# Two-layer encoder with differential and latent attention, dense and expert feed-forward

A Trainium2 kernel in raw Bass, and a series of changes to it. Each change is traced through the code, then its result is given.

The sync queue loads fp32 weight tiles of four units into `raw` slots. For each unit the scalar engine copies a rounded part into `w_hi`, the vector engine subtracts to get `w_lo`, and the tensor engine forms three products; `loaded`, `hi_ready`, `lo_ready` and `unit_used` order this ring of six units. Each layer runs twelve attention jobs, then a dense feed-forward block in layer 0 and eight experts in layer 1. For each expert, one-hot `pick` matrices gather up to 128 tokens and scatter the result back, and a second pass under `some_over` serves experts with more tokens. The residual `x` stays in SBUF, and `x_added` counts the finished additions that the norms wait for.

## The inputs

The reference program's inputs, by name, type and shape:

~~~text
x: float32 [1, 256, 1024]
positions: int32 [1, 256]
w_in: float32 [2, 1024, 1952]
w_out: float32 [2, 1024, 1024]
norm_mix: float32 [2, 1024]
norm_ffn: float32 [2, 1024]
da_lambda_q1: float32 [2, 64]
da_lambda_k1: float32 [2, 64]
da_lambda_q2: float32 [2, 64]
da_lambda_k2: float32 [2, 64]
da_subln: float32 [2, 128]
mla_q_norm: float32 [2, 256]
mla_w_uq: float32 [2, 256, 384]
mla_kv_norm: float32 [2, 128]
mla_w_ukv: float32 [2, 128, 768]
ffn_w_gate: float32 [1, 1024, 2816]
ffn_w_up: float32 [1, 1024, 2816]
ffn_w_down: float32 [1, 2816, 1024]
moe_router: float32 [1, 1024, 8]
moe_w_gate: float32 [1, 8, 1024, 3584]
moe_w_up: float32 [1, 8, 1024, 3584]
moe_w_down: float32 [1, 8, 3584, 1024]
norm_final: float32 [1024]
~~~

## The kernel

This version passes the check below. Parts that the changes do not touch are left out, as marked.

~~~python
from contextlib import ExitStack
import numpy as np
import concourse.bass as bass
from concourse import mybir
P = 128
D = 1024
S = 256
TOKS = S // P
KC = D // P
DEPTH = 2
NORM_EPS, SUBLN_EPS = 1e-6, 1e-5
DA_HEADS, DA_DIM, DA_V = 4, 64, 128
DA_COLS = DA_HEADS * 2 * DA_DIM
HALF = DA_DIM // 2
ML_HEADS, NOPE, ROPE, ML_V = 4, 64, 32, 128
ML_QK = NOPE + ROPE
Q_RANK, KV_RANK = 256, 128
ML_Q_COLS = ML_HEADS * ML_QK
KV_HEAD = NOPE + ML_V
KV_COLS = ML_HEADS * KV_HEAD
REST = Q_RANK + KV_RANK + ROPE
IN_COLS = 3 * DA_COLS + REST
FREQS = HALF + ROPE // 2
FF_DENSE, FF_EXPERT = 2816, 3584
EXPERTS = 8
FB = 512
DENSE_STEPS = -(-FF_DENSE // FB)
DENSE_LAST = FF_DENSE - (DENSE_STEPS - 1) * FB
STEPS = FF_EXPERT // FB
UNIT = 1024
TILE_UNITS = 4
SLOTS = 3
MOE_SLOTS = 6
RING = 6
AHEAD = 5
LAYER_UNITS = (4 + 2) * TILE_UNITS
DENSE_UNITS = 2 * TILE_UNITS * DENSE_STEPS + TILE_UNITS * (DENSE_STEPS - 1) + DENSE_LAST // P
DENSE_TILES = 3 * DENSE_STEPS
STEP_UNITS, STEP_TILES = 3 * TILE_UNITS, 3
EXPERT_UNITS, EXPERT_TILES = STEPS * STEP_UNITS, STEPS * STEP_TILES
LAYER_TILES = 6
UNIT0 = (0, LAYER_UNITS + DENSE_UNITS)
TILE0 = (0, LAYER_TILES + DENSE_TILES)
MOE_UNIT, MOE_TILE = UNIT0[1] + LAYER_UNITS, TILE0[1] + LAYER_TILES
DENSE_UNIT, DENSE_TILE = LAYER_UNITS, LAYER_TILES
SHORT_TILE = DENSE_TILE + DENSE_TILES - 1
SHORT_BY = TILE_UNITS - DENSE_LAST // P
PAIR = 2
PAIR_STEPS = (STEPS - 3) // PAIR
assert STEP_UNITS % RING == 0 and STEP_TILES % SLOTS == 0 and PAIR * STEP_TILES % MOE_SLOTS == 0
assert EXPERTS % PAIR == 0 and PAIR * EXPERT_TILES % MOE_SLOTS == 0 and (STEPS - 3) % PAIR == 0
JOBS = 12
DA_JOBS = DA_HEADS * TOKS
JOB_UNITS = {3: 18, 5: 19, 7: 20, 9: 21}
JOB_AHEAD = 22
TWO_PI = 2 * np.pi
_C1 = float(np.float32(np.round(TWO_PI * 2**7) / 2**7))
_C2 = float(np.float32(np.round((TWO_PI - _C1) * 2**19) / 2**19))
_C3 = float(np.float32(TWO_PI - _C1 - _C2))
PI_DOWN = 3.1415925
NORM_PARTS, HEAD_PARTS = 4, 2
LAYER_PARTS = 2 * NORM_PARTS + HEAD_PARTS
IN_TILES = ((3 * DA_COLS, REST), (0, DA_COLS), (DA_COLS, DA_COLS), (2 * DA_COLS, DA_COLS))
def parts_before(norm):
    return norm // 2 * LAYER_PARTS + norm % 2 * (NORM_PARTS + HEAD_PARTS)
def lambda_init(layer):
    return 0.8 - 0.6 * float(np.exp(-0.3 * layer))
def rope_freqs():
    f = [1.0 / (np.float32(10000.0) ** (np.arange(0, d, 2, dtype=np.float32) / np.float32(d))) for d in (DA_DIM, ROPE)]
    return np.concatenate(f).astype(np.float32)[None, :]
class Place:
    group, slots, tile0, earlier = 1, SLOTS, 0, 0
    def __init__(self, unit, tile, e=None, fb=None):
        self.unit, self.tile, self.e, self.fb = unit, tile, e, fb
    def at(self, unit, tile, e=None, fb=None):
        return Place(unit, tile, e, fb)
    def plus(self, units, tiles):
        return self.at(self.unit + units, self.tile + tiles, self.e, self.fb)
    def turn(self, fb):
        return self.at(self.unit, self.tile, self.e, fb)
    def _dyn(self, n, per_expert, per_step):
        for reg, per in ((self.e, per_expert), (self.fb, per_step)):
            if reg is not None:
                n = reg * (per * self.group) + n
        return n
    def used(self, i):
        return self._dyn(self.unit + i + 1, EXPERT_UNITS, STEP_UNITS)
    def ring(self, i):
        return (self.unit + i) % RING
    def slot(self, j):
        return (self.tile + j - self.tile0) % self.slots
    def loaded(self, j):
        loads = (self.tile + j - self.tile0) // self.slots + 1 + (self.earlier if self.slot(j) < SLOTS else 0)
        n = 16 * loads
        for reg, tiles in ((self.e, EXPERT_TILES), (self.fb, STEP_TILES)):
            if reg is not None:
                n = reg * (16 * self.group * tiles // self.slots) + n
        return n
    def freed(self, j):
# ... lines 100 to 102 left out
        elif t >= SLOTS and t < self.tile0 + SLOTS:
            t -= SLOTS
        else:
            return None
        short = SHORT_BY if t >= SHORT_TILE else 0
        return self._dyn(TILE_UNITS * (t + 1) - short, EXPERT_UNITS, STEP_UNITS)
class ExpertPlace(Place):
    group, slots, tile0, earlier = PAIR, MOE_SLOTS, MOE_TILE, MOE_TILE // SLOTS
    def at(self, unit, tile, e=None, fb=None):
        return ExpertPlace(unit, tile, e, fb)
def encoder(nc, x_in, positions, w_in, w_out, norm_mix, norm_ffn, lq1, lk1, lq2, lk2, da_subln, mla_q_norm, mla_w_uq,
# ... lines 114 to 116 left out
    ALU, ACT, AX = mybir.AluOpType, mybir.ActivationFunctionType, mybir.AxisListType
    with ExitStack() as ctx:
        def sb(name, shape, dt=F32):
            return ctx.enter_context(nc.sbuf_tensor(name, shape, dt))
        def sem(name):
            return ctx.enter_context(nc.semaphore(name))
        TILE = TILE_UNITS * UNIT
# ... lines 124 to 139 left out
        ARENA = 15232
        arena = sb("arena", [P, ARENA])
        used_cols = [0]
        def cut(cols):
            a = used_cols[0]
            used_cols[0] = a + cols
            assert used_cols[0] <= ARENA
            return arena[:, a:a + cols]
        def view(ap, pattern, **sizes):
            return ap.rearrange(pattern, **sizes)
# ... lines 150 to 172 left out
        MOE_AT = 2 * TILE
# ... lines 174 to 176 left out
        MOE_END = MOE_AT + 2 * FB
# ... lines 178 to 233 left out
        psum = ctx.enter_context(nc.psum_tensor("psum", [P, 8, 512], F32))
# ... lines 235 to 275 left out
        GATHER_BANKS = (3, 4, 7, 1)
        SCATTER_BANKS = (3, 4, 7, 6)
# ... lines 278 to 289 left out
        def cols_of(step, moe):
            return DENSE_LAST if not moe and step == DENSE_STEPS - 1 else FB
        block = ctx.enter_context(nc.Block())
        @block.sync
        def _(sp):
# ... lines 295 to 303 left out
            def load_gain(k):
                if k >= 2:
                    sp.wait_ge(h_ready, parts_before(k - 2) + NORM_PARTS)
                sp.dma_start(gain[k % 2][:, :], gains_v[k].to_broadcast([P, D])).then_inc(gain_loaded[k % 2], 16)
# ... lines 308 to 352 left out
            attention(1)
            def experts(unit0, tile0):
                def head(e, place):
                    tiles = [mgate_v[e, :, :, 0:FB], mup_v[e, :, :, 0:FB]]
                    for i in range(2):
                        tiles += [mgate_v[e, :, :, (i + 1) * FB:(i + 2) * FB], mup_v[e, :, :, (i + 1) * FB:(i + 2) * FB],
                                  mdown_v[e, i]]
                    for j, src in enumerate(tiles):
                        if place.tile + j == MOE_TILE + 3 and place.e is None:
                            sp.wait_ge(o_ready, DEPTH * JOBS)
                        if place.tile + j == MOE_TILE + 5 and place.e is None:
                            sp.wait_ge(h_split, TOKS)
                        load(place, j, src)
                def rest_of(e, place):
                    with sp.Fori(0, PAIR_STEPS) as i:
                        step = place.plus(8 + 2 * STEP_UNITS, 2 + 2 * STEP_TILES).turn(i)
                        for n in range(PAIR):
                            at = bass.ds((i * PAIR + (3 + n)) * FB, FB)
                            load(step, n * STEP_TILES, mgate_v[e, :, :, at])
                            load(step, n * STEP_TILES + 1, mup_v[e, :, :, at])
                            load(step, n * STEP_TILES + 2, mdown_v[e, i * PAIR + (2 + n)])
                    load(place.plus(EXPERT_UNITS - 4, EXPERT_TILES - 1), 0, mdown_v[e, STEPS - 1])
                head(0, ExpertPlace(unit0, tile0))
                if unit0 == MOE_UNIT:
                    load_gain(4)
                def pair(p, reg, more):
                    place = ExpertPlace(unit0, tile0, e=reg)
                    if reg is None:
                        place = place.plus(p * PAIR * EXPERT_UNITS, p * PAIR * EXPERT_TILES)
                    rest_of(p * PAIR, place)
                    head(p * PAIR + 1, place.plus(EXPERT_UNITS, EXPERT_TILES))
                    rest_of(p * PAIR + 1, place.plus(EXPERT_UNITS, EXPERT_TILES))
                    if more:
                        head(p * PAIR + 2, place.plus(PAIR * EXPERT_UNITS, PAIR * EXPERT_TILES))
                with sp.Fori(0, EXPERTS // PAIR - 1) as p:
                    pair(p, p, True)
                pair(EXPERTS // PAIR - 1, None, False)
# ... lines 390 to 399 left out
        def _(pool):
            pool.memset(ident[:, :], 0.0).then_inc(iotas, 1)
            pool.memset(before[:, :], 1.0).then_inc(iotas, 1)
            pool.memset(ones[:, :], 1.0).then_inc(consts, 1)
            pool.memset(eps_t[:, 0:1], NORM_EPS).then_inc(consts, 1)
            pool.memset(eps_t[:, 1:2], SUBLN_EPS).then_inc(consts, 1)
            pool.wait_ge(iotas, 2)
            pool.affine_select(out=ident[:, :], in_=ident[:, :], compare_op=ALU.not_equal, fill=1.0, base=0,
                               pattern=[[-1, P]], channel_multiplier=1).then_inc(consts, 1)
            pool.affine_select(out=before[:, :], in_=before[:, :], compare_op=ALU.is_gt, fill=0.0, base=0,
                               pattern=[[1, P]], channel_multiplier=-1).then_inc(consts, 1)
            pool.iota(slot_no[:, :], pattern=[[1, P]], base=0, channel_multiplier=0,
                      allow_small_or_imprecise_dtypes=True).then_inc(consts, 1)
            pool.iota(expert_no[:, :, :], pattern=[[0, TOKS], [1, EXPERTS]], base=-EXPERTS, channel_multiplier=0,
                      allow_small_or_imprecise_dtypes=True).then_inc(consts, 1)
        CONSTS = 7
        @block.scalar
        def _(sc):
            steps = [0]
            def chain(ins):
                steps[0] += 1
                ins.then_inc(astep, 1)
                sc.wait_ge(astep, steps[0])
            def high(place, units, cols=FB):
                for i in units:
                    if i % TILE_UNITS == 0:
                        sc.wait_ge(loaded[place.slot(i // TILE_UNITS)], place.loaded(i // TILE_UNITS))
                    if place.unit + i >= RING:
                        sc.wait_ge(unit_used, place.used(i - RING))
                    src = raw[place.slot(i // TILE_UNITS)][:, i % TILE_UNITS * UNIT:(i % TILE_UNITS + 1) * UNIT]
                    dst = w_hi[place.ring(i)][:, :]
                    if cols < FB:
                        src = src.rearrange("p (c n) -> p c n", c=2)[:, :, 0:cols]
                        dst = dst.rearrange("p (c n) -> p c n", c=2)[:, :, 0:cols]
                    sc.activation(dst, src, ACT.Copy).then_inc(hi_ready, 1)
            def norm(k):
                if k:
                    sc.wait_ge(x_added, {1: 2, 2: 3, 3: 6, 4: 7}[k])
                else:
                    sc.wait_ge(x_loaded[0], 16)
                chain(sc.activation(h[:, 0, :], x[:, 0, :], ACT.Square, scale=D ** -0.5, accum_out=mean_sq[:, 0:1]))
                if k == 0:
                    sc.wait_ge(consts, CONSTS)
                sc.wait_ge(sq_ready, k + 1)
                sc.activation(norm_sd[:, :], mean_sq[:, :], ACT.Sqrt, bias=eps_t[:, 0:1]).then_inc(sd_ready, 1)
            def root_table():
                chain(sc.activation(junk[:, 0:1], eps_t[:, 0:1], ACT.Sqrt))
            def turn(k, first_bank):
                for g in range(4):
                    sc.wait_ge(turned, 4 * k + g + 1)
                    t, c = g % 2, 4 * (g // 2)
                    sc.activation(hT_hi[:, c:c + 4, t * P:(t + 1) * P],
                                  bank[first_bank + g].rearrange("p (c t) -> p c t", c=4), ACT.Copy).then_inc(tT_hi, 1)
            def heads_of(b, heads=ML_HEADS):
                return b[:, 0:ML_Q_COLS].rearrange("p (h c) -> p h c", c=ML_QK)
            def attention(l):
                place = Place(UNIT0[l], TILE0[l])
                high(place, range(AHEAD, 7))
                sc.wait_ge(unit_used, place.used(3))
                for t in range(TOKS):
# ... lines 460 to 488 left out
                    sc.wait_ge(da_turned, 4 * l + g + 1)
                    sc.activation(qT_da[:, 2 * g:2 * g + 2, :], bank[g].rearrange("p (h t) -> p h t", h=2),
                                  ACT.Copy, scale=DA_DIM ** -0.5).then_inc(da_qT, 1)
                for g in range(2):
                    sc.wait_ge(ml_turned, 4 * l + g + 1)
                    sc.activation(qT_ml[0:ML_QK, 2 * g:2 * g + 2, :], bank[2 + g][0:ML_QK, :].rearrange("p (h t) -> p h t", h=2),
                                  ACT.Copy, scale=ML_QK ** -0.5).then_inc(ml_qT, 1)
                base = JOBS * l
                for i in range(JOBS + 3):
                    if i in JOB_UNITS:
                        high(place, [JOB_UNITS[i]])
                    j = i
                    if j < JOBS:
                        sc.wait_ge(max_ready, base + j + 1)
                        if j >= 2:
                            sc.wait_ge(probs_turned, base + j - 1)
                        for c in range(2):
                            ins = sc.activation(probs[j % 2][:, c, :], scores[j % 2][:, c, :], ACT.Exp,
                                                bias=neg_max[:, j, c:c + 1], accum_out=row_sum[:, j, c:c + 1])
                        ins.then_inc(probs_ready, 1)
                    j = i - 2
                    if 0 <= j < JOBS:
                        n = S if j < DA_JOBS else 2 * S
                        sc.wait_ge(probs_turned, base + j + 1)
                        if j >= 2:
# ... lines 514 to 516 left out
                    if 0 <= j < DA_JOBS:
                        sc.wait_ge(o_ready, base + j + 1)
                        t, hd = j % 2, j // 2
                        ins = sc.activation(o_squares[:, j, :], h[:, t, hd * P:(hd + 1) * P], ACT.Square, scale=DA_V ** -0.5,
                                            accum_out=o_sq[:, t, hd:hd + 1])
                        if j == DA_JOBS - 1:
                            chain(ins)
                            sc.activation(o_sd[:, :, :], o_sq[:, :, :], ACT.Sqrt, bias=eps_t[:, 1:2]).then_inc(o_sd_ready, 1)
                turn(3 * l + 1, 0)
                high(place, range(JOB_AHEAD, 24))
                nxt = (Place, ExpertPlace)[l](UNIT0[l] + LAYER_UNITS, TILE0[l] + LAYER_TILES)
                high(nxt, range(AHEAD))
                norm(2 * l + 1)
                turn(3 * l + 2, 0)
            def silu_of(step, fb_count, toks, cols):
                sc.wait_ge(unit_used, step.used(3))
                if not (isinstance(fb_count, int) and fb_count == 1):
                    sc.wait_ge(act_ready, fb_count - 1)
                for t in range(toks):
                    ins = sc.activation(silu[toks][:, t, 0:cols], bank[t][:, 0:cols], ACT.Silu)
                ins.then_inc(silu_ready, 1)
            def act_hi(count, toks, banks, chunks):
                for t in range(toks):
                    sc.wait_ge(act_turned, count + t + 1)
                    sc.activation(aT_hi[:, 0:chunks, t * P:(t + 1) * P],
                                  bank[banks[t]][:, 0:chunks * P].rearrange("p (c t) -> p c t", c=chunks),
                                  ACT.Copy).then_inc(aT_hi_ready, 1)
# ... lines 544 to 554 left out
            attention(0)
            high(Place(DENSE_UNIT, DENSE_TILE), range(AHEAD, 8))
            silu_of(Place(DENSE_UNIT, DENSE_TILE), 1, TOKS, FB)
            with sc.Fori(0, DENSE_STEPS - 2) as i:
                step = Place(DENSE_UNIT + 8, DENSE_TILE + 2, fb=i)
                high(step, range(0, AHEAD))
                act_hi(i * TOKS, TOKS, (2, 3), FB // P)
                high(step, range(AHEAD, 9))
                silu_of(step, i + 2, TOKS, FB)
                high(step, range(9, 12))
            last = Place(DENSE_UNIT + 8 + STEP_UNITS * (DENSE_STEPS - 2), DENSE_TILE + 2 + STEP_TILES * (DENSE_STEPS - 2))
            high(last, range(0, AHEAD), DENSE_LAST)
            act_hi((DENSE_STEPS - 2) * TOKS, TOKS, (2, 3), FB // P)
            high(last, range(AHEAD, 8), DENSE_LAST)
            high(last, [8])
            silu_of(last, DENSE_STEPS, TOKS, DENSE_LAST)
            high(last, range(9, 12 + DENSE_LAST // P))
            root_table()
            act_hi((DENSE_STEPS - 1) * TOKS, TOKS, (2, 3), DENSE_LAST // P)
            high(Place(UNIT0[1], TILE0[1]), range(4), REST)
            high(Place(UNIT0[1], TILE0[1]), [4])
            norm(2)
            turn(3, 4)
            attention(1)
            sc.wait_ge(routed_ps, 1)
            for t in range(TOKS):
                sc.activation(h_hi[:, t, :], h[:, t, :], ACT.Copy).then_inc(h_hi_ready, 1)
            sc.wait_ge(router_d, 1)
            sc.activation(rs["e"][:, :], rs["d"][:, :], ACT.Exp).then_inc(router_exp, 1)
            def experts(unit0, tile0, fb0, tok0, e0):
                def gather_out(e):
                    for g in range(4):
                        sc.wait_ge(gathered, (e + e0) * 4 + g + 1)
                        dst = (g_hi, g_lo)[g // 2]
                        sc.activation(dst[:, g % 2 * 4:g % 2 * 4 + 4, :], bank[GATHER_BANKS[g]].rearrange("p (c t) -> p c t", c=4),
                                      ACT.Copy).then_inc(g_ready, 1)
                def y_out(nxt):
                    sc.wait_ge(unit_used, nxt.used(-1))
                    for half in range(2):
                        sc.activation(y_hi[:, half * 512:(half + 1) * 512], bank[5 + half], ACT.Copy,
                                      scale=slot_gate[:, 0:1]).then_inc(y_hi_ready, 1)
                def step0(e, place, units):
                    high(place, units)
                    silu_of(place, e * STEPS + (fb0 + 1), 1, FB)
                def steps(e, place):
                    def step_of(step, n):
                        high(step, range(0, AHEAD))
                        act_hi(e * STEPS + n + (tok0 - 1), 1, (2,), FB // P)
                        high(step, range(AHEAD, 9))
                        silu_of(step, e * STEPS + n + (fb0 + 1), 1, FB)
                        high(step, range(9, 12))
                    step = place.plus(8, 2)
                    high(step, range(3))
                    sc.wait_ge(pick_turned, e + (e0 + 1))
                    sc.activation(slot_gate[:, :], bank[5][:, S:S + 1], ACT.Copy)
                    sc.activation(pickT[:, :, :], bank[5][:, 0:S].rearrange("p (t s) -> p t s", t=TOKS),
                                  ACT.Copy).then_inc(pickT_ready, 1)
                    high(step, range(3, 9))
                    silu_of(step, e * STEPS + (fb0 + 2), 1, FB)
                    act_hi(e * STEPS + tok0, 1, (2,), FB // P)
                    high(step, range(9, 12))
                    step_of(step.plus(STEP_UNITS, STEP_TILES), 2)
# ... lines 617 to 621 left out
                    high(tail, range(2))
                    act_hi(e * STEPS + (tok0 + STEPS - 1), 1, (2,), FB // P)
                    high(tail, [2])
                def change(e, nxt):
                    gather_out(e + 1)
                    high(nxt, range(-1, 3))
                    y_out(nxt)
                    step0(e + 1, nxt, range(3, 8))
                def pair(p, place, more):
                    for n in range(PAIR):
                        here, nxt = place.plus(n * EXPERT_UNITS, n * EXPERT_TILES), place.plus((n + 1) * EXPERT_UNITS, (n + 1) * EXPERT_TILES)
                        steps(p * PAIR + n, here)
                        if more or n < PAIR - 1:
                            change(p * PAIR + n, nxt)
                        else:
                            high(nxt, [-1])
                            if e0 == 0:
                                root_table()
                            y_out(nxt)
                first = ExpertPlace(unit0, tile0)
                if e0:
                    high(first, range(AHEAD))
                gather_out(0)
                step0(0, first, range(AHEAD, 8))
                with sc.Fori(0, EXPERTS // PAIR - 1) as p:
                    pair(p, ExpertPlace(unit0, tile0, e=p), True)
                p = EXPERTS // PAIR - 1
                pair(p, first.plus(p * PAIR * EXPERT_UNITS, p * PAIR * EXPERT_TILES), False)
            experts(MOE_UNIT, MOE_TILE, DENSE_STEPS, DENSE_STEPS * TOKS, 0)
            sc.wait_ge(flag_ready, 1)
            some_over = sc.value_load(over_i[0:1, 0:1], min_val=0, max_val=1)
            with sc.If(some_over == 1):
                experts(MOE_UNIT + EXPERTS * EXPERT_UNITS, MOE_TILE + EXPERTS * EXPERT_TILES,
                        DENSE_STEPS + EXPERTS * STEPS, DENSE_STEPS * TOKS + EXPERTS * STEPS, EXPERTS)
                sc.wait_ge(x_added, 8)
            norm(4)
        @block.vector
        def _(ve):
            steps_done = [0]
            def chain(ins):
                steps_done[0] += 1
                ins.then_inc(vstep, 1)
                ve.wait_ge(vstep, steps_done[0])
            def low(place, units, cols=FB):
                for i in units:
                    ve.wait_ge(hi_ready, place.used(i))
                    src = raw[place.slot(i // TILE_UNITS)][:, i % TILE_UNITS * UNIT:(i % TILE_UNITS + 1) * UNIT]
                    hi, lo = w_hi[place.ring(i)][:, :].bitcast(F32), w_lo[place.ring(i)][:, :]
                    if cols < FB:
                        src, hi, lo = (a.rearrange("p (c n) -> p c n", c=2)[:, :, 0:cols] for a in (src, hi, lo))
                    ve.tensor_tensor(lo, src, hi, ALU.subtract).then_inc(lo_ready, 1)
            def norm(k):
                if k == 0:
                    ve.wait_ge(x_loaded[1], 16)
                elif k < 4:
                    ve.wait_ge(x_added, {1: 2, 2: 4, 3: 6}[k])
                ve.tensor_tensor_reduce(h[:, 1, :], x[:, 1, :], x[:, 1, :], 1.0 / D, 0.0, ALU.mult, ALU.add,
                                        mean_sq[:, 1:2]).then_inc(sq_ready, 1)
                ve.wait_ge(sd_ready, k + 1)
                chain(ve.reciprocal(norm_r[:, :], norm_sd[:, :]))
                ve.wait_ge(gain_loaded[k % 2], 16 * (k // 2 + 1))
                if k == 0:
                    ve.wait_ge(x_loaded[0], 16)
                for g in range(4):
                    t, half = (g % 2, g // 2) if k < 4 else (g // 2, g % 2)
                    part = slice(half * 512, (half + 1) * 512)
                    ve.scalar_tensor_tensor(out=h[:, t, part], in0=x[:, t, part], scalar=norm_r[:, t:t + 1],
                                            in1=gain[k % 2][:, part], op0=ALU.mult, op1=ALU.mult).then_inc(h_ready, 1)
            def turn(k, first_bank):
                for g in range(4):
                    ve.wait_ge(tT_hi, 4 * k + g + 1)
                    t, c = g % 2, 4 * (g // 2)
                    at = (slice(None), slice(c, c + 4), slice(t * P, (t + 1) * P))
                    ve.tensor_tensor(hT_lo[at], bank[first_bank + g].rearrange("p (c t) -> p c t", c=4),
                                     hT_hi[at].bitcast(F32), ALU.subtract).then_inc(tT_lo, 1)
# ... lines 697 to 716 left out
            def attention(l):
                place = Place(UNIT0[l], TILE0[l])
                low(place, range(AHEAD, 7))
                if l == 0:
                    tables()
# ... lines 722 to 758 left out
                    ve.wait_ge(da_turned, 4 * l + 3 + g)
                    ve.tensor_copy(kT_da[:, 2 * g:2 * g + 2, :],
                                   bank[6 + g].rearrange("p (h t) -> p h t", h=2)).then_inc(da_kT, 1)
                for g in range(2):
                    ve.wait_ge(ml_turned, 4 * l + 3 + g)
                    ve.tensor_copy(kT_ml[0:ML_QK, 2 * g:2 * g + 2, :],
                                   bank[4 + g][0:ML_QK, :].rearrange("p (h t) -> p h t", h=2)).then_inc(ml_kT, 1)
                base = JOBS * l
                for i in range(JOBS + 4):
                    if i in JOB_UNITS:
                        low(place, [JOB_UNITS[i]])
                    j = i
                    if j < JOBS:
                        ve.wait_ge(scored, base + j + 1)
                        ve.tensor_reduce(neg_max[:, j, :], scores[j % 2], AX.X, ALU.max, negate=True).then_inc(max_ready, 1)
                    j = i - 1
                    if 0 <= j < JOBS:
                        ve.wait_ge(probs_ready, base + j + 1)
                        ins = ve.reciprocal(row_inv[:, j, :], row_sum[:, j, :])
                        if j < DA_JOBS:
# ... lines 779 to 798 left out
                    if 0 <= j < JOBS:
                        ve.wait_ge(pv_ready, base + j + 1)
                        if j < DA_JOBS:
                            t, hd = j % 2, j // 2
                            ins = ve.tensor_scalar(h[:, t, hd * P:(hd + 1) * P], bank[6 + j % 2][:, 0:P],
                                                   row_inv[:, j, 0:1], None, ALU.mult)
                        else:
                            t, pair = j % 2, (j - DA_JOBS) // 2
                            for c in range(2):
                                col = DA_HEADS * DA_V + (2 * pair + c) * P
                                ins = ve.tensor_scalar(h[:, t, col:col + P], bank[6 + j % 2][:, c * P:(c + 1) * P],
                                                       row_inv[:, j, c:c + 1], None, ALU.mult)
                        ins.then_inc(o_ready, 1)
                turn(3 * l + 1, 0)
                low(place, range(JOB_AHEAD, 24))
                nxt = (Place, ExpertPlace)[l](UNIT0[l] + LAYER_UNITS, TILE0[l] + LAYER_TILES)
                low(nxt, [0])
                for n in range(2):
                    ve.wait_ge(unit_used, place.used(19 + 4 * n))
                    for t in range(TOKS):
                        xs = x[:, t, n * 512:(n + 1) * 512]
                        ins = ve.tensor_tensor(xs, xs, bank[4 + 2 * n + t], ALU.add)
                    ins.then_inc(x_added, 1)
                    if n == 0:
                        low(nxt, range(1, AHEAD))
                norm(2 * l + 1)
                turn(3 * l + 2, 0)
# ... lines 826 to 875 left out
            attention(0)
            low(Place(DENSE_UNIT, DENSE_TILE), range(AHEAD, 8))
            multiply(Place(DENSE_UNIT, DENSE_TILE).used(7), 1, TOKS, (2, 3), FB)
            with ve.Fori(0, DENSE_STEPS - 2) as i:
                step = Place(DENSE_UNIT + 8, DENSE_TILE + 2, fb=i)
                low(step, range(0, AHEAD))
                act_lo(i * TOKS, TOKS, (2, 3), FB // P)
                low(step, range(AHEAD, 12))
                multiply(step.used(7), i + 2, TOKS, (2, 3), FB)
            last = Place(DENSE_UNIT + 8 + STEP_UNITS * (DENSE_STEPS - 2), DENSE_TILE + 2 + STEP_TILES * (DENSE_STEPS - 2))
            low(last, range(0, AHEAD), DENSE_LAST)
            act_lo((DENSE_STEPS - 2) * TOKS, TOKS, (2, 3), FB // P)
            low(last, range(AHEAD, 8), DENSE_LAST)
            low(last, range(8, 12))
            multiply(last.used(7), DENSE_STEPS, TOKS, (2, 3), DENSE_LAST)
# ... lines 891 to 894 left out
            for t in range(TOKS):
                if t < TOKS - 1:
                    ve.wait_ge(dense_summed, t + 1)
                else:
                    ve.wait_ge(unit_used, Place(UNIT0[1], TILE0[1]).used(-1))
                for half in range(2):
                    xs = x[:, t, half * 512:(half + 1) * 512]
                    ins = ve.tensor_tensor(xs, xs, bank[4 + 2 * t + half][:, :], ALU.add)
                ins.then_inc(x_added, 1)
            norm(2)
            turn(3, 4)
# ... lines 906 to 908 left out
            def wide(a):
                return a[:, :].unsqueeze(2).to_broadcast(shape)
# ... lines 911 to 930 left out
            ranks = bank[6][:, 0:TOKS * EXPERTS].rearrange("p (t e) -> p t e", t=TOKS)
            chain(ve.tensor_copy(rank[0][:, :, 0:EXPERTS], ranks))
            def gates():
                ve.wait_ge(router_exp, 1)
                chain(ve.tensor_scalar(rs["e1"][:, :], rs["e"][:, :], 1.0, None, ALU.add))
                chain(ve.reciprocal(rs["g1"][:, :], rs["e1"][:, :]))
                chain(ve.tensor_tensor(rs["g2"][:, :], rs["g1"][:, :], rs["e"][:, :], ALU.mult))
                ve.tensor_tensor(rt["w1"][:, :, :], rt["first"][:, :, :], wide(rs["g1"]), ALU.mult)
                chain(ve.tensor_tensor(rt["w2"][:, :, :], rt["second"][:, :, :], wide(rs["g2"]), ALU.mult))
                chain(ve.tensor_tensor(share[:, :, 0:EXPERTS], rt["w1"][:, :, :], rt["w2"][:, :, :], ALU.add))
                ve.tensor_scalar(rank[1][:, :, 0:EXPERTS], ranks, -float(P), None, ALU.add)
                chain(ve.tensor_reduce(most[:, :], bank[6][:, TOKS * EXPERTS:(TOKS + 1) * EXPERTS], AX.X, ALU.max))
                chain(ve.tensor_scalar(over[:, :], most[:, :], float(P), None, ALU.is_gt))
                ve.tensor_copy(over_i[:, :], over[:, :]).then_inc(flag_ready, 1)
            def experts(unit0, tile0, fb0, tok0, e0, ranks):
                def col(table, t, e):
                    return table[:, t, bass.ds(e, 1)] if not isinstance(e, int) else table[:, t, e:e + 1]
                def choose(e):
                    for t in range(TOKS):
                        ins = ve.tensor_scalar(pick[:, t, :], slot_no[:, :], col(ranks, t, e), col(mask, t, e),
                                               ALU.is_equal, ALU.mult)
                    ins.then_inc(pick_ready, 1)
                def y_out(e):
                    for half in range(2):
                        part = slice(half * 512, (half + 1) * 512)
                        ve.wait_ge(y_hi_ready, (e + e0) * 2 + half + 1)
                        ve.scalar_tensor_tensor(out=y_lo[:, part], in0=bank[5 + half], scalar=slot_gate[:, 0:1],
                                                in1=y_hi[:, part].bitcast(F32), op0=ALU.mult, op1=ALU.subtract).then_inc(y_lo_ready, 1)
                def add_out(e):
                    for g in range(4):
                        ve.wait_ge(scattered, (e + e0) * 4 + g + 1)
                        t, half = g % 2, g // 2
                        xs = x[:, t, half * 512:(half + 1) * 512]
                        ve.tensor_tensor(xs, xs, bank[SCATTER_BANKS[g]], ALU.add).then_inc(scatter_added, 1)
                def block0(e, place):
                    low(place.plus(8, 2), range(3))
                    multiply(place.used(7), e * STEPS + (fb0 + 1), 1, (1,), FB)
                def steps(e, place, more):
                    def step_of(step, n):
                        low(step, range(0, AHEAD))
                        act_lo(e * STEPS + n + (tok0 - 1), 1, (2,), FB // P)
                        low(step, range(AHEAD, 12))
                        multiply(step.used(7), e * STEPS + n + (fb0 + 1), 1, (1,), FB)
                    step = place.plus(8, 2)
                    low(step, range(3, 9))
                    act_lo(e * STEPS + tok0, 1, (2,), FB // P)
                    low(step, range(9, 12))
                    multiply(step.used(7), e * STEPS + (fb0 + 2), 1, (1,), FB)
                    if more:
                        ve.wait_ge(pick_turned, e + (e0 + 1))
                        choose(e + 1)
                    step_of(step.plus(STEP_UNITS, STEP_TILES), 2)
# ... lines 983 to 987 left out
                    low(tail, range(2))
                    act_lo(e * STEPS + (tok0 + STEPS - 1), 1, (2,), FB // P)
                    low(tail, range(2, 4))
                def pair(p, place, more):
                    for n in range(PAIR):
                        here, nxt = place.plus(n * EXPERT_UNITS, n * EXPERT_TILES), place.plus((n + 1) * EXPERT_UNITS, (n + 1) * EXPERT_TILES)
                        more_here = more or n < PAIR - 1
                        steps(p * PAIR + n, here, more_here)
                        if more_here:
                            low(nxt, range(3))
                        y_out(p * PAIR + n)
                        if more_here:
                            low(nxt, range(3, 8))
                            block0(p * PAIR + (n + 1), nxt)
                            add_out(p * PAIR + n)
                first = ExpertPlace(unit0, tile0)
                choose(0)
                if e0:
                    low(first, range(AHEAD))
                else:
                    gates()
                low(first, range(AHEAD, 8))
                block0(0, first)
                with ve.Fori(0, EXPERTS // PAIR - 1) as p:
                    pair(p, ExpertPlace(unit0, tile0, e=p), True)
                p = EXPERTS // PAIR - 1
                pair(p, first.plus(p * PAIR * EXPERT_UNITS, p * PAIR * EXPERT_TILES), False)
                add_out(EXPERTS - 1)
                ve.wait_ge(scatter_added, (e0 + EXPERTS) * 4 + 3)
                ve.sem_inc(x_added, 1)
                ve.wait_ge(scatter_added, (e0 + EXPERTS) * 4 + 4)
            ve.sem_inc(scatter_added, 4)
            experts(MOE_UNIT, MOE_TILE, DENSE_STEPS, DENSE_STEPS * TOKS, 0, rank[0])
            ve.wait_ge(flag_ready, 1)
            some_over = ve.value_load(over_i[0:1, 0:1], min_val=0, max_val=1)
            with ve.If(some_over == 1):
                experts(MOE_UNIT + EXPERTS * EXPERT_UNITS, MOE_TILE + EXPERTS * EXPERT_TILES,
                        DENSE_STEPS + EXPERTS * STEPS, DENSE_STEPS * TOKS + EXPERTS * STEPS, EXPERTS, rank[1])
            norm(4)
        @block.tensor
        def _(pe):
            def product(out_ap, a_hi, a_lo, b_hi, b_lo, first, last):
                pe.matmul(out_ap, a_hi, b_hi, start=first, stop=False)
                pe.matmul(out_ap, a_hi, b_lo, start=False, stop=False)
                return pe.matmul(out_ap, a_lo, b_hi, start=False, stop=last)
            def columns(place, i0, a_hi, a_lo, toks, banks, cols, turned_now=None):
                for u in range(TILE_UNITS):
                    if turned_now is not None and u % 2 == 0:
# ... lines 1036 to 1059 left out
            def turn(k, first_bank, waits):
                for g in range(4):
                    pe.wait_ge(*waits[g])
                    t, c0 = g % 2, 4 * (g // 2)
                    for c in range(4):
                        ins = pe.transpose(bank[first_bank + g][:, c * P:(c + 1) * P], h[:, t, (c0 + c) * P:(c0 + c + 1) * P],
                                           ident[:, :])
                    ins.then_inc(turned, 1)
            def turn_norm(k, norm, first_bank):
                turn(k, first_bank, [(h_ready, parts_before(norm) + g + 1) for g in range(4)])
# ... lines 1070 to 1178 left out
            Y = (4, 5, 6, 7)
# ... lines 1180 to 1211 left out
            E = EXPERTS
# ... lines 1213 to 1217 left out
            pe.matmul(bank[6][:, 2 * E:3 * E], ones[:, :], m[1], start=False, stop=True).then_inc(ranked_ps, 1)
            def experts(unit0, tile0, fb0, tok0, e0):
                def gather(e):
                    pe.wait_ge(pick_ready, e + (e0 + 1))
                    for g in range(4):
                        src = (h_hi, h_lo)[g // 2]
                        if isinstance(e, int) and e0 == 0 and g % 2 == 0:
                            pe.wait_ge(*((h_hi_ready, TOKS) if g == 0 else (h_split, TOKS)))
                        for c in range(4):
                            k = 4 * (g % 2) + c
# ... lines 1228 to 1231 left out
                def gate(e, place):
                    pe.wait_ge(g_ready, (e + e0) * 4 + 4)
                    columns(place, 0, g_hi, g_lo, 1, (0,), FB)
                def turn_pick(e):
# ... lines 1236 to 1243 left out
                def steps(e, reg):
                    step = Place(unit0 + 8, tile0 + 2, e=reg)
                    if reg is None:
                        step = step.plus(e * EXPERT_UNITS, e * EXPERT_TILES)
                    pe.wait_ge(silu_ready, e * STEPS + (fb0 + 1))
                    columns(step, 0, g_hi, g_lo, 1, (0,), FB)
                    turn_act(e * STEPS + (fb0 + 1), 1, (2,), FB // P)
                    columns(step, 4, g_hi, g_lo, 1, (1,), FB)
                    pe.wait_ge(aT_lo_ready, e * STEPS + (tok0 + 1))
                    pe.wait_ge(pickT_ready, e + (e0 + 1))
                    pe.wait_ge(scatter_added, (e + e0) * 4 + 4)
                    down(step, 8, 1, (5, 6), FB // P, True, False)
                    turn_act(e * STEPS + (fb0 + 2), 1, (2,), FB // P)
                    with pe.Fori(0, STEPS - 2) as i:
                        step = Place(step.unit + STEP_UNITS, step.tile + STEP_TILES, e=reg, fb=i)
                        pe.wait_ge(silu_ready, e * STEPS + i + (fb0 + 2))
                        columns(step, 0, g_hi, g_lo, 1, (0,), FB)
                        columns(step, 4, g_hi, g_lo, 1, (1,), FB)
                        pe.wait_ge(aT_lo_ready, e * STEPS + i + (tok0 + 2))
                        down(step, 8, 1, (5, 6), FB // P, False, False)
                        turn_act(e * STEPS + i + (fb0 + 3), 1, (2,), FB // P)
                    return Place(step.unit + STEP_UNITS * (STEPS - 2), step.tile + STEP_TILES * (STEPS - 2), e=reg)
                def finish(e, place):
                    pe.wait_ge(aT_lo_ready, e * STEPS + (tok0 + STEPS))
                    down(place, 0, 1, (5, 6), FB // P, False, True)
                def scatter(e):
                    for g in range(4):
                        t, half = g % 2, g // 2
                        pe.wait_ge(y_lo_ready, (e + e0) * 2 + half + 1)
                        part = slice(half * 512, (half + 1) * 512)
                        pe.matmul(bank[SCATTER_BANKS[g]], pickT[:, t, :], y_hi[:, part], start=True, stop=False)
# ... lines 1275 to 1298 left out
_INS = ["x", "positions", "w_in", "w_out", "norm_mix", "norm_ffn", "da_lambda_q1", "da_lambda_k1", "da_lambda_q2",
        "da_lambda_k2", "da_subln", "mla_q_norm", "mla_w_uq", "mla_kv_norm", "mla_w_ukv", "ffn_w_gate", "ffn_w_up",
        "ffn_w_down", "moe_router", "moe_w_gate", "moe_w_up", "moe_w_down", "norm_final"]
def kernel(**inputs):
# ... lines 1303 to 1306 left out
    for name in _INS + ["rope_freqs"]:
        a = rope_freqs() if name == "rope_freqs" else np.ascontiguousarray(inputs[name])
        arrays[f"in_{name}"] = a
        args.append(nc.dram_tensor(f"in_{name}", a.shape, mybir.dt.from_np(a.dtype), kind="ExternalInput").ap())
    out = nc.dram_tensor("out_x", (1, S, D), mybir.dt.float32, kind="ExternalOutput").ap()
# ... lines 1312 to 1315 left out
~~~

## The check

Each version is built for the chip and then run in the instruction-level simulator with its race detector on. The run must end, and the outputs must be finite and agree with the reference within bounds. A version can fail by a data race (a PSUM bank conflict among them), a semaphore race, a deadlock, NaN or inf, wrong values, a read of memory that it has not written, or a refusal by the build. The simulator fills memory that was never written with NaN and refuses most reads of bytes that still belong to an earlier tile.

## Change 1, to the kernel above

This one passes the check and is taken as given; a later change starts from it.

~~~diff
--- before.py
+++ after.py
@@ -51,8 +51,6 @@
 assert EXPERTS % PAIR == 0 and PAIR * EXPERT_TILES % MOE_SLOTS == 0 and (STEPS - 3) % PAIR == 0
 JOBS = 12
 DA_JOBS = DA_HEADS * TOKS
-JOB_UNITS = {3: 18, 5: 19, 7: 20, 9: 21}
-JOB_AHEAD = 22
 TWO_PI = 2 * np.pi
 _C1 = float(np.float32(np.round(TWO_PI * 2**7) / 2**7))
 _C2 = float(np.float32(np.round((TWO_PI - _C1) * 2**19) / 2**19))
@@ -495,8 +493,6 @@
                                   ACT.Copy, scale=ML_QK ** -0.5).then_inc(ml_qT, 1)
                 base = JOBS * l
                 for i in range(JOBS + 3):
-                    if i in JOB_UNITS:
-                        high(place, [JOB_UNITS[i]])
                     j = i
                     if j < JOBS:
                         sc.wait_ge(max_ready, base + j + 1)
@@ -523,7 +519,7 @@
                             chain(ins)
                             sc.activation(o_sd[:, :, :], o_sq[:, :, :], ACT.Sqrt, bias=eps_t[:, 1:2]).then_inc(o_sd_ready, 1)
                 turn(3 * l + 1, 0)
-                high(place, range(JOB_AHEAD, 24))
+                high(place, range(18, 24))
                 nxt = (Place, ExpertPlace)[l](UNIT0[l] + LAYER_UNITS, TILE0[l] + LAYER_TILES)
                 high(nxt, range(AHEAD))
                 norm(2 * l + 1)
@@ -765,8 +761,6 @@
                                    bank[4 + g][0:ML_QK, :].rearrange("p (h t) -> p h t", h=2)).then_inc(ml_kT, 1)
                 base = JOBS * l
                 for i in range(JOBS + 4):
-                    if i in JOB_UNITS:
-                        low(place, [JOB_UNITS[i]])
                     j = i
                     if j < JOBS:
                         ve.wait_ge(scored, base + j + 1)
@@ -810,7 +804,7 @@
                                                        row_inv[:, j, c:c + 1], None, ALU.mult)
                         ins.then_inc(o_ready, 1)
                 turn(3 * l + 1, 0)
-                low(place, range(JOB_AHEAD, 24))
+                low(place, range(18, 24))
                 nxt = (Place, ExpertPlace)[l](UNIT0[l] + LAYER_UNITS, TILE0[l] + LAYER_TILES)
                 low(nxt, [0])
                 for n in range(2):
@@ -940,7 +934,7 @@
                 chain(ve.tensor_tensor(share[:, :, 0:EXPERTS], rt["w1"][:, :, :], rt["w2"][:, :, :], ALU.add))
                 ve.tensor_scalar(rank[1][:, :, 0:EXPERTS], ranks, -float(P), None, ALU.add)
                 chain(ve.tensor_reduce(most[:, :], bank[6][:, TOKS * EXPERTS:(TOKS + 1) * EXPERTS], AX.X, ALU.max))
-                chain(ve.tensor_scalar(over[:, :], most[:, :], float(P), None, ALU.is_gt))
+                chain(ve.tensor_scalar(over[:, :], most[:, :], 0.0, None, ALU.is_gt))
                 ve.tensor_copy(over_i[:, :], over[:, :]).then_inc(flag_ready, 1)
             def experts(unit0, tile0, fb0, tok0, e0, ranks):
                 def col(table, t, e):
@@ -1001,11 +995,11 @@
                             block0(p * PAIR + (n + 1), nxt)
                             add_out(p * PAIR + n)
                 first = ExpertPlace(unit0, tile0)
+                if e0 == 0:
+                    gates()
                 choose(0)
                 if e0:
                     low(first, range(AHEAD))
-                else:
-                    gates()
                 low(first, range(AHEAD, 8))
                 block0(0, first)
                 with ve.Fori(0, EXPERTS // PAIR - 1) as p:
@@ -1017,12 +1011,12 @@
                 ve.sem_inc(x_added, 1)
                 ve.wait_ge(scatter_added, (e0 + EXPERTS) * 4 + 4)
             ve.sem_inc(scatter_added, 4)
-            experts(MOE_UNIT, MOE_TILE, DENSE_STEPS, DENSE_STEPS * TOKS, 0, rank[0])
+            experts(MOE_UNIT, MOE_TILE, DENSE_STEPS, DENSE_STEPS * TOKS, 0, rank[1])
             ve.wait_ge(flag_ready, 1)
             some_over = ve.value_load(over_i[0:1, 0:1], min_val=0, max_val=1)
             with ve.If(some_over == 1):
                 experts(MOE_UNIT + EXPERTS * EXPERT_UNITS, MOE_TILE + EXPERTS * EXPERT_TILES,
-                        DENSE_STEPS + EXPERTS * STEPS, DENSE_STEPS * TOKS + EXPERTS * STEPS, EXPERTS, rank[1])
+                        DENSE_STEPS + EXPERTS * STEPS, DENSE_STEPS * TOKS + EXPERTS * STEPS, EXPERTS, rank[0])
             norm(4)
         @block.tensor
         def _(pe):
~~~

## Change 2, on top of change 1

~~~diff
--- before.py
+++ after.py
@@ -519,7 +519,7 @@
                             chain(ins)
                             sc.activation(o_sd[:, :, :], o_sq[:, :, :], ACT.Sqrt, bias=eps_t[:, 1:2]).then_inc(o_sd_ready, 1)
                 turn(3 * l + 1, 0)
-                high(place, range(18, 24))
+                high(place, range(16 + AHEAD, 24))
                 nxt = (Place, ExpertPlace)[l](UNIT0[l] + LAYER_UNITS, TILE0[l] + LAYER_TILES)
                 high(nxt, range(AHEAD))
                 norm(2 * l + 1)
@@ -565,7 +565,6 @@
             high(last, [8])
             silu_of(last, DENSE_STEPS, TOKS, DENSE_LAST)
             high(last, range(9, 12 + DENSE_LAST // P))
-            root_table()
             act_hi((DENSE_STEPS - 1) * TOKS, TOKS, (2, 3), DENSE_LAST // P)
             high(Place(UNIT0[1], TILE0[1]), range(4), REST)
             high(Place(UNIT0[1], TILE0[1]), [4])
@@ -631,8 +630,6 @@
                             change(p * PAIR + n, nxt)
                         else:
                             high(nxt, [-1])
-                            if e0 == 0:
-                                root_table()
                             y_out(nxt)
                 first = ExpertPlace(unit0, tile0)
                 if e0:
~~~

The change starts the scalar engine's `high` call after `turn(3 * l + 1, 0)` at unit `16 + AHEAD` instead of 18, and drops both `root_table()` calls. Two things are to be checked: whether every unit that `low(place, range(18, 24))` takes has been written to `w_hi` and counted in `hi_ready`, and whether the remaining `chain` waits on `astep` match the increments made.

`AHEAD` is 5, so the call now covers units 21, 22 and 23, while `low(place, range(18, 24))` still takes six units. Units 18, 19 and 20 get no `w_hi` write and no `hi_ready` increment. In `high`, the wait on `loaded` stands under `i % TILE_UNITS == 0`, which for tile 5 is unit 20. In layer 0, unit 21 therefore reads `raw[2]` (5 % 3) with only unit 8's wait for tile 2, a count of 16, behind it. Tile 5's load brings that semaphore to 32. The wait `unit_used` >= 16 protects `w_hi[3]` and does not order the DMA.

The scalar read of `raw[2]` therefore races with the sync queue's DMA write. The stale `w_hi` in `low` is met later: unit 18 there waits for `hi_ready` at 19, and the nineteenth increment comes from this same activation for unit 21.

Each `chain` call on `sc` adds one to `steps[0]`, one increment to `astep` and one wait for that number. Both removed calls ran once, outside `Fori` and `If`, so counts and waits fall together and `astep` holds.

Verdict: it fails with a data race.

Result: the version failed with a data race.

~~~text
RaceCondition: Single-core race (core 0)
READ(raw2) without proper synchronization with prior op WRITE(raw2) that updates weights_loaded2 to 32, but this READ only waited on weights_loaded2 >= 16. The prior op is SDMA packets on HWDGE queue of SP (qSPDynamicHW) engines 0,1,2,3,4,5,6,7,8,9,10,11,12,13,14,15 (#21 on engine 0).
Prior Instruction I-76 :  SP DMACopy wait:S[lo_ready]>=12 out=[dt.float32@raw2_set:[[4096, 128], [512, 8], [1, 512]]] in=[dt.float32@in_w_out_set+512:[[1024, 128], [131072, 8], [1, 512]]] queue=qSPDynamicHW mode=Copy oob_is_err=True cce_op=AluOpType.bypass single_packet=False ant_dge_precooked=True  update:S[weights_loaded2]+=16
[cut]
~~~

## Change 3, to the kernel above

~~~diff
--- before.py
+++ after.py
@@ -653,7 +653,6 @@
             with sc.If(some_over == 1):
                 experts(MOE_UNIT + EXPERTS * EXPERT_UNITS, MOE_TILE + EXPERTS * EXPERT_TILES,
                         DENSE_STEPS + EXPERTS * STEPS, DENSE_STEPS * TOKS + EXPERTS * STEPS, EXPERTS)
-                sc.wait_ge(x_added, 8)
             norm(4)
         @block.vector
         def _(ve):
@@ -674,7 +673,7 @@
                 if k == 0:
                     ve.wait_ge(x_loaded[1], 16)
                 elif k < 4:
-                    ve.wait_ge(x_added, {1: 2, 2: 4, 3: 6}[k])
+                    ve.wait_ge(x_added, {1: 2, 2: 3, 3: 5}[k])
                 ve.tensor_tensor_reduce(h[:, 1, :], x[:, 1, :], x[:, 1, :], 1.0 / D, 0.0, ALU.mult, ALU.add,
                                         mean_sq[:, 1:2]).then_inc(sq_ready, 1)
                 ve.wait_ge(sd_ready, k + 1)
~~~

The change removes the scalar engine's wait for `x_added` at 8 inside the `If`, and lowers the vector engine's `x_added` waits in `norm(2)` and `norm(3)` by one. Two things are to be checked: whether the lowered waits still cover the last adds into `x[:, 1, :]` before `tensor_tensor_reduce` reads it, and whether `sc` reads `x[:, 0, :]` in `norm(4)` only after the second pass's adds.

`x_added` stands at 2 after `attention(0)`. The dense loop then adds one per token block: the adds for `t` = 0 bring it to 3, and the second add into `x[:, 1, :]` brings it to 4. `norm(2)` on `ve` follows at once and now waits for 3, which the adds into `x[:, 0, :]` already satisfy. The two adds into `x[:, 1, 0:512]` and `x[:, 1, 512:1024]` sit directly before the `tensor_tensor_reduce` that reads all 1024 columns.

Sharing a queue does not order them: the Trainium skill's VectorE page says that the drain between instructions does not make a same-engine read-after-write safe. No semaphore wait covers either add, so the read of `x[:, 1, :]` races with them, starting with the first half. `norm(3)` repeats the fault later: its wait for 5 covers only the `n` = 0 adds, and those for `n` = 1 write columns 512 to 1023.

In `norm(4)`, `sc` waits for `x_added` at 7, which the first `experts` pass reaches. If the branch is taken, the second pass's last adds into `x[:, 0, :]`, those of expert 7, are not covered. That fault lies behind `norm(2)` in program order.

Verdict: it fails with a data race.

Result: the version failed with a data race.

~~~text
RaceCondition: Single-core race (core 0)
READ(x) without proper synchronization with prior op WRITE(x) which is DVE instruction #303, but this READ is only synchronized with DVE instructions through #302.
Prior Instruction I-4907 : DVE TensorTensor wait:S[unit_used]>=94 out=[dt.float32@x_set+1024:[[2048, 128], [1, 512]]] in=[dt.float32@x_set+1024:[[2048, 128], [1, 512]], dt.float32@psum_set+3072:[[4096, 128], [1, 512]]] op=AluOpType.add 
[cut]
~~~

## Change 4, to the kernel above

~~~diff
--- before.py
+++ after.py
@@ -569,7 +569,6 @@
             high(last, [8])
             silu_of(last, DENSE_STEPS, TOKS, DENSE_LAST)
             high(last, range(9, 12 + DENSE_LAST // P))
-            root_table()
             act_hi((DENSE_STEPS - 1) * TOKS, TOKS, (2, 3), DENSE_LAST // P)
             high(Place(UNIT0[1], TILE0[1]), range(4), REST)
             high(Place(UNIT0[1], TILE0[1]), [4])
@@ -635,8 +634,6 @@
                             change(p * PAIR + n, nxt)
                         else:
                             high(nxt, [-1])
-                            if e0 == 0:
-                                root_table()
                             y_out(nxt)
                 first = ExpertPlace(unit0, tile0)
                 if e0:
~~~

The change drops the scalar engine's two `root_table()` calls, one at the end of the dense layer and one before the last `y_out` of the first `experts` pass. Two things are to be checked: whether the remaining `chain` waits on `astep` match the increments made, and whether every scalar read after the removed calls, `slot_gate` in `y_out` included, is ordered after its write without their `astep` wait.

Each `chain` call on `sc` adds one to `steps[0]` while the program is built, attaches one increment of `astep` and waits for that same number. The first removed call is straight-line code. The second ran only with `more` false, `n` = 1 and `e0 == 0`, in the last `pair`, outside both `Fori` and `If`. Each ran once, so later numbers and increments fall together: by one after the first, by two for the `chain` in `norm(4)`.

After the first call, `act_hi` waits on `act_turned`, and `norm(2)` keeps its own `chain` between writing and reading `mean_sq`. `slot_gate` is written in `steps`, before the `pickT` activation that raises `pickT_ready` on the same strict FIFO queue. The tensor engine waits for `pickT_ready` at 8 before expert 7's first `down`. `y_out(nxt)` waits for `unit_used` at 790, the end of that expert's units, so its read of `slot_gate` comes after the write.

The removed `Sqrt` only wrote `junk[:, 0:1]`. The Trainium skill's ScalarE page says that the compiler places a table load before every activation needing one, so later roots keep their values.

Verdict: it passes the check.

Result: the version passed the check.
